# A change to a kernel

A Trainium2 kernel in raw Bass. Each change is traced through the code before it is run; then its result is given, and at the end why.

## The inputs

From the reference program:

~~~python
D_MODEL = 1024
BATCH = 1
SEQ = 1024
DEPTH = 2
DEC_BATCH = 8
DEC_SEQ = 8
PAST_LEN = 2048
PAGE_SIZE = 128
N_EVEN = (DEPTH + 1) // 2
N_ODD = DEPTH // 2
HEAD_DIM = 64
NSA_HEADS = 8
NSA_KV_HEADS = 2
NSA_GROUP = NSA_HEADS // NSA_KV_HEADS
CMP_BLOCK = 64
SEL_BLOCK = CMP_BLOCK
CMP_HIDDEN = 64
SEL_TOPK = 16
NSA_WINDOW = 512
SEL_FORCE = 1.0e4
SSM_HEADS = 8
SSM_HEAD_DIM = 64
SSM_D_INNER = SSM_HEADS * SSM_HEAD_DIM
SSM_GROUPS = 2
SSM_STATE = 128
SSM_CONV = 4
SSM_CHUNK = 128
SSM_CONV_DIM = SSM_D_INNER + 2 * SSM_GROUPS * SSM_STATE
SWA_HEADS = 16
SWA_KV_HEADS = 2
SWA_GROUP = SWA_HEADS // SWA_KV_HEADS
SWA_WINDOW = 128
FFN_HIDDEN = -(-8 * D_MODEL // (3 * 256)) * 256
Q_BLK = 128
RMS_EPS = 1e-6
NSA_WIDTH = NSA_HEADS * HEAD_DIM
NSA_KV_WIDTH = 2 * NSA_KV_HEADS * HEAD_DIM
EVEN_SPLITS = (NSA_WIDTH, NSA_KV_WIDTH, NSA_KV_WIDTH, NSA_KV_WIDTH, 3 * NSA_HEADS, SSM_D_INNER, SSM_CONV_DIM, SSM_HEADS)
EVEN_PROJ = sum(EVEN_SPLITS)
F32 = jnp.float32
~~~

The reference program's inputs, by name, type and shape:

~~~text
x_prompt: float32 [1, 1024, 1024]
x_sample: float32 [8, 8, 1024]
cache_nsa_cmp_kv: float32 [1, 160, 128, 2, 2, 64]
cache_nsa_slc_kv: float32 [1, 160, 128, 2, 2, 64]
state_nsa_win_kv: float32 [1, 8, 512, 2, 2, 64]
state_ssm: float32 [1, 8, 8, 64, 128]
state_ssm_conv: float32 [1, 8, 3, 1024]
state_swa_kv: float32 [1, 8, 128, 2, 2, 64]
page_table: int32 [8, 16]
norm_mix: float32 [2, 1024]
norm_ffn: float32 [2, 1024]
norm_final: float32 [1024]
w_in_even: float32 [1, 1024, 2848]
w_out_even: float32 [1, 1024, 1024]
cmp_pe_k: float32 [1, 64, 64]
cmp_w1_k: float32 [1, 64, 64, 64]
cmp_w2_k: float32 [1, 64, 64]
cmp_pe_v: float32 [1, 64, 64]
cmp_w1_v: float32 [1, 64, 64, 64]
cmp_w2_v: float32 [1, 64, 64]
ssm_conv_w: float32 [1, 4, 1024]
ssm_conv_b: float32 [1, 1024]
ssm_dt_bias: float32 [1, 8]
ssm_a_log: float32 [1, 8]
ssm_d: float32 [1, 8]
ssm_norm: float32 [1, 512]
w_in_odd: float32 [1, 1024, 1280]
w_out_odd: float32 [1, 1024, 1024]
swa_sinks: float32 [1, 16]
w_gate_up: float32 [2, 1024, 5632]
w_down: float32 [2, 2816, 1024]
~~~

## The kernel

This version passes the check below. Parts that the changes do not touch are left out, as marked.

~~~python
from contextlib import ExitStack
import numpy as np
import concourse.bass as bass
from concourse import mybir
F32 = mybir.dt.float32
F32R = mybir.dt.float32r
I32 = mybir.dt.int32
ALU = mybir.AluOpType
ACT = mybir.ActivationFunctionType
AX_X = mybir.AxisListType.X
P = 128
HALF = 64
# ... lines 13 to 16 left out
DL = 8
TS = NB * DL
T = SEQ + TS
# ... lines 20 to 23 left out
NPAGE = PAST // PAGE
ALLPAGES = NB * NPAGE
HD = 64
G = 2
# ... lines 28 to 72 left out
def constants():
# ... lines 74 to 77 left out
    s0, s1 = slopes(G * R0), slopes(G * R1)
# ... lines 79 to 84 left out
    c["bias_swa"] = np.stack([np.where((d1 >= 0) & (d1 <= WIN1), -s1[g * R1 + r] * d1, NEG)
# ... lines 86 to 101 left out
    dn = t[:, None, None] - (j % DL)[None, None]
    c["dec_new"] = np.where(own & (dn >= 0), -sl[:, None, None] * dn, NEG)
# ... lines 104 to 110 left out
    sl1 = s1[g1 * R1 + r1]
# ... lines 112 to 114 left out
    dn = t[:, None, None] - (j % DL)[None, None]
    c["swa_new"] = np.where(own & (dn >= 0), -sl1[:, None, None] * dn, NEG)
# ... lines 117 to 142 left out
        self.engine, self.sem, self.n = engine, sem, 0
# ... lines 144 to 147 left out
def build(nc, d, const):
    ctx = ExitStack()
    with ctx:
# ... lines 151 to 153 left out
        def sem(name):
            if name not in sems:
                sems[name] = ctx.enter_context(nc.semaphore(name))
            return sems[name]
        x0, h0, kv0, q0, z0, b0, w0 = 0, 8704, 17408, 24536, 28888, 33240, 42160
        c0, d0, e0 = h0 + KC * T, h0 + 2 * KC * T, h0 + 3 * KC * T
# ... lines 160 to 166 left out
        spots = rounded(h0, [f"spot{k}" for k in range(3 * KC)], [T] * 3 * KC)
# ... lines 168 to 173 left out
        arena = sb("arena", [P, ARENA])
        def at(start, *shape, parts=P):
            size = int(np.prod(shape))
            v = arena[0:parts, start:start + size]
            if len(shape) == 2:
                v = v.rearrange("p (a b) -> p a b", a=shape[0])
            if len(shape) == 3:
                v = v.rearrange("p (a b c) -> p a b c", a=shape[0], b=shape[1])
            if len(shape) == 4:
                v = v.rearrange("p (a b c e) -> p a b c e", a=shape[0], b=shape[1], c=shape[2])
            return v
        xT = at(x0, KC, T)
        hT = at(h0, KC, T)
# ... lines 187 to 196 left out
        spot_b, spot_d = ([at(o + k * T, T, 1)[:, :, 0] for k in range(KC)] for o in (h0, d0))
# ... lines 198 to 214 left out
        cst = sb("cst", [P, 2 * 368])
# ... lines 216 to 218 left out
        sinks = sb("sinks", [P, R1, G])
# ... lines 220 to 224 left out
        small = sb("small", [P, 64])
# ... lines 226 to 231 left out
        unit_free = [sem("unit_free0"), sem("unit_free1")]
# ... lines 233 to 313 left out
        class Engine:
            def __init__(self, e, ns, chain):
                self.e, self.ns, self.stage, self.panel, self.seen = e, ns, 0, 0, [0, 0]
                self.dense = 0
                self.chain = Chain(e, sem(f"chain_{chain}")) if chain else None
# ... lines 319 to 348 left out
        BATCH = ((0, 80), (80, ALLPAGES))
# ... lines 350 to 369 left out
        pe_hid = cst[:, 712:714]
        acc = [at(kv0 + k * T, T, 1)[:, :, 0] for k in range(2)]
        causal, causal8 = cst[:, 0:128], cst[0:TS, 128:192]
        own_seq, last_tok = cst[0:TS, 192:200], cst[0:TS, 200:264]
        conv_pack = cst[:, 264:264 + XC * 27].rearrange("p (c k) -> p c k", c=XC)
        kcp, vcp = cst[:, 480:480 + PCB], cst[:, 496:624]
        adt = cst[:, 624:624 + NT * SH].rearrange("p (i h) -> p i h", h=SH)
        dt_bias, a_exp = cst[:, 696:704], cst[:, 704:712]
# ... lines 378 to 385 left out
        m_de = [small[:, 8 * k:8 * k + 8] for k in range(2)]
        m_all = [small[:, 16 + 8 * k:24 + 8 * k] for k in range(2)]
# ... lines 388 to 413 left out
        def load(e, name, after=None):
# ... lines 415 to 430 left out
        rs_flat = rstd[:].rearrange("p a b -> p (a b)")[:, 0:T]
# ... lines 432 to 482 left out
        class Evict:
            def __init__(self, e, act):
                self.e, self.act, self.n = e, act, 0
            def __call__(self, count=1):
                for _ in range(count):
# ... lines 488 to 493 left out
                    copy = nc.scalar.copy if self.act else nc.vector.tensor_copy
# ... lines 495 to 498 left out
                    if kind == "kv":
                        n = tile_n(i)
                        dst = kvt[0:n, i, (u - 1) * 256:u * 256] if u else cmp_raw[:, i] if i < PT else cmp_new
                        if u == 0:
                            copy(gd[0:n, i], src[0:n, WCOL:WCOL + 32])
                        copy(dst, src[0:n, 0:WCOL]).then_inc(done, 1)
                    elif kind == "q":
                        nc.scalar.mul(qT[:, u, a:b], src, HD ** -0.5).then_inc(done, 1)
                    elif kind == "z":
                        copy(zT[:, u, a:b], src).then_inc(done, 1)
                    elif b > SEQ:
                        copy(xbc[:, u, XPAD + a:XPAD + SEQ], src[:, 0:SEQ - a])
                        copy(tail[:, u, :, XPAD:], src[:, SEQ - a:].rearrange("p (b t) -> p b t", b=NB)).then_inc(done, 1)
                    else:
                        copy(xbc[:, u, XPAD + a:XPAD + b], src).then_inc(done, 1)
# ... lines 514 to 614 left out
        def front_dve(dve, E):
            v, ch = nc.vector, E.chain
# ... lines 617 to 620 left out
            v.tensor_copy(sinkx.rearrange("p (h t) -> p h t", t=DL),
                          row40[0:1, 0:16].unsqueeze(2).to_broadcast([1, 16, DL])).then_inc(sem("front_dve"), 1)
            step_wait(dve, "pe", "sink_row")
            v.tensor_copy(cols[:], ps[:, 6, 0:84])
            v.tensor_scalar(sinks[:], ps[:, 6, 128:144].rearrange("p (g r) -> p r g", g=G), -1.0, None, ALU.mult)
# ... lines 626 to 633 left out
            for step in range(NT + 2):
                if step < NT:
# ... lines 636 to 639 left out
                    ch(v.reciprocal(rtok[0:n, i:i + 1], rtok[0:n, i:i + 1]))
                    v.tensor_scalar(xn[i % 2][0:n], xin[i][0:n], rtok[0:n, i:i + 1], None, ALU.mult)\
                        .then_inc(sem("x_normed"), 1)
                if 1 <= step <= NT:
                    i, n = step - 1, tile_n(step - 1)
                    dve.wait_ge(sem("normed_tr"), i + 1)
                    for h in range(2):
                        g = cols[:, gain("mix") + 4 * h:gain("mix") + 4 * h + 4]
                        mm = v.tensor_tensor(hT[:, 4 * h:4 * h + 4, toks(i)],
                                             ps[:, h, 0:4 * n].rearrange("p (c t) -> p c t", c=4),
                                             g.unsqueeze(2).to_broadcast([P, 4, n]), ALU.mult)
# ... lines 651 to 678 left out
        def softplus_dve(dve, E):
            v, ch = nc.vector, E.chain
            x, e, e2, s = soft
            dt = dtok[:, :, 0:8]
            ch(v.tensor_tensor(x, gd[:, :, 24:32], dt_bias.unsqueeze(1).to_broadcast([P, NT, SH]), ALU.add))
# ... lines 684 to 688 left out
            ch(v.reciprocal(e2, e2))
# ... lines 690 to 696 left out
            v.scalar_tensor_tensor(out=adt, in0=dt, scalar=-1.0, in1=a_exp.unsqueeze(1).to_broadcast([P, NT, SH]),
# ... lines 698 to 703 left out
        def taps_dve(dve, E, c):
# ... lines 705 to 710 left out
            for k in range(1, CONV):
# ... lines 712 to 714 left out
                if k < CONV - 1:
                    E.chain(i)
# ... lines 717 to 729 left out
        def values_dve(dve, E, batch):
            s0, s1 = BATCH[batch][0] // NPAGE, BATCH[batch][1] // NPAGE
            step_wait(dve, "pe", f"values{batch}")
            for k, s in enumerate(range(s0, s1, 4)):
                e = min(s + 4, s1)
                i = nc.vector.tensor_copy(vc[:, s:e, :], ps[0:NCB, 2 + k, 0:(e - s) * P].rearrange("p (b c) -> p b c", b=e - s))
            i.then_inc(sem("front_dve"), 1)
        def front_act(act, E):
# ... lines 738 to 741 left out
            def root(i):
                n = tile_n(i)
                x_loaded(act, i)
                E.chain(nc.scalar.activation(sq_junk[0:n], xin[i][0:n], ACT.Square, accum_out=rtok[0:n, i:i + 1]))
# ... lines 746 to 748 left out
            for step in range(NT + 2):
                if step < NT:
                    i, n = step, tile_n(step)
                    act.wait_ge(sem("raw_tr"), i + 1)
                    for h in range(2):
                        mm = nc.scalar.copy(xraw[:, 4 * h:4 * h + 4, toks(i)],
# ... lines 755 to 761 left out
            nc.scalar.activation(a_exp, a_exp, ACT.Exp)
            step_wait(act, "dve", "abs_dt")
            nc.scalar.activation(soft[1], soft[1], ACT.Exp, scale=-1.0).then_inc(sem("front_act"), 1)
# ... lines 765 to 795 left out
        def lay_rows(E, dst, src):
            E.chain(nc.gpsimd.tensor_copy(by_element(dst), src.rearrange("p i (k g e) -> p (i k) g e", k=2, g=G)))
# ... lines 798 to 862 left out
        def page_loads(e, pool_view, slot, first, count, semaphore):
            pages = [e.value_load(table[0:1, first + i:first + i + 1], min_val=0, max_val=159) for i in range(count)]
            for i, page in enumerate(pages):
                e.dma_start(slot(i), page_of(pool_view, page)).then_inc(semaphore, 16)
# ... lines 867 to 903 left out
        def ssm_pe(pe, E, piece):
            def before(c):
# ... lines 906 to 915 left out
                if c == PT:
                    nc.tensor.matmul(ps[0:TS, 1, 320:328], last_tok, dtok[0:TS, PT, 8:16], start=True, stop=True)
                    for h in range(SH):
                        j = h // 2
                        nc.tensor.matmul(ps[h % 2 * HD:(h % 2 + 1) * HD, 1, 448 + 8 * j:456 + 8 * j],
                                         adt[0:TS, PT, h:h + 1].to_broadcast([TS, HD]), own_seq, start=True, stop=True)
                for h in range(SH):
                    mm = nc.tensor.matmul(ps[:, 2 + h // 4, (h % 4) * n:(h % 4 + 1) * n],
                                          adt[0:n, c, h:h + 1].to_broadcast([n, P]), causal if c < PT else causal8,
# ... lines 925 to 998 left out
        def ssm_dve(dve, E):
            v, ch = nc.vector, E.chain
            def operands(c):
# ... lines 1002 to 1006 left out
                v.tensor_tensor(m_xdt[s][0:n], ps[0:n, 0].rearrange("p (h e) -> p h e", h=SH),
                                dtok[0:n, c, 0:8].unsqueeze(2).to_broadcast([n, SH, HD]), ALU.mult)
                if c == PT:
                    v.tensor_tensor(m_de[s][0:n], ps[0:n, 1, 320:328], dtok[0:n, c, 8:16], ALU.subtract)
                v.tensor_tensor(m_cb[s][0:n, :, 0:n], ps[0:n, 1, 256:512].rearrange("p (g t) -> p g t", g=G)[:, :, 0:n],
                                (causal if c < PT else causal8).unsqueeze(1).to_broadcast([n, G, n]), ALU.mult)
                for g in range(G):
                    ac = ps[0:n, 2 + g, 0:4 * n].rearrange("p (h t) -> p h t", h=4)
                    dt = dtok[0:n, c, 8 + 4 * g:12 + 4 * g]
                    if c < PT:
                        v.tensor_tensor(m_de[s][0:n, 4 * g:4 * g + 4], ac[:, :, n - 1], dt, ALU.subtract)
                    i = v.tensor_tensor(m_seg[s][0:n, 4 * g:4 * g + 4, 0:n], ac, dt.unsqueeze(2).to_broadcast([n, 4, n]),
                                        ALU.subtract)
# ... lines 1020 to 1023 left out
                v.tensor_tensor(m_xw[s][0:n], m_xdt[s][0:n], m_de[s][0:n].unsqueeze(2).to_broadcast([n, SH, HD]), ALU.mult)
                if c < PT:
                    ch(v.tensor_copy(m_all[s], m_eac[s][:, :, n - 1]))
                for g in range(G):
                    e = m_eac[s][:, 4 * g:4 * g + 4, 0:n]
                    v.tensor_tensor(e, e, xc[:, 6 + g, t].unsqueeze(1).to_broadcast([P, 4, n]), ALU.mult)
                dve.wait_ge(sem("ssm_l"), k + 1)
                for g in range(G):
                    e = m_seg[s][0:n, 4 * g:4 * g + 4, 0:n]
                    i = v.tensor_tensor(e, e, m_cb[s][0:n, g, 0:n].unsqueeze(1).to_broadcast([n, 4, n]), ALU.mult)
# ... lines 1034 to 1040 left out
            def state_and_output(c):
# ... lines 1042 to 1044 left out
                else:
                    ch(v.tensor_tensor(m_st[:], m_st[:], m_all[(c + 1) % 2].unsqueeze(2).to_broadcast([P, SH, HD]), ALU.mult))
# ... lines 1047 to 1051 left out
            for g in range(G):
                i = v.tensor_tensor(m_bd[g], m_bt[0][0:TS, g].unsqueeze(1).to_broadcast([TS, NB, SN]),
                                    own_seq.unsqueeze(2).to_broadcast([TS, NB, SN]), ALU.mult)
            i.then_inc(sem("front_dve"), 1)
            for j in range(4):
                dve.wait_ge(sem("s_new_mm"), j + 1)
                for b in range(NB):
                    i = v.scalar_tensor_tensor(out=s0_in[:, b, j], in0=s0_in[:, b, j],
                                               scalar=small[:, 32 + 8 * j + b:33 + 8 * j + b],
# ... lines 1061 to 1084 left out
        def scores_max_dve(dve, E):
            v, ch = nc.vector, E.chain
# ... lines 1087 to 1090 left out
            v.tensor_tensor(s3, s3, cm.unsqueeze(2).to_broadcast([P, 64, PCB]), ALU.subtract).then_inc(sem("front_dve"), 1)
        def scores_p_dve(dve, E):
            v, ch = nc.vector, E.chain
# ... lines 1094 to 1097 left out
            ch(v.reciprocal(cden, cden))
# ... lines 1099 to 1102 left out
            v.tensor_tensor(s3, s3, cden.unsqueeze(2).to_broadcast([P, 64, PCB]), ALU.mult).then_inc(sem("front_dve"), 1)
        def ssm_act(act, E, evict):
            def operands(c):
# ... lines 1106 to 1108 left out
                if c == PT:
                    nc.scalar.activation(small[:, 32:64], ps[:, 1, 448:480], ACT.Exp)
                nc.scalar.copy(m_bt[s][0:n], ps[0:n, 1, 0:256].rearrange("p (g e) -> p g e", g=G))
                for g in range(G):
                    i = nc.scalar.activation(m_eac[s][:, 4 * g:4 * g + 4, 0:n],
                                             ps[:, 2 + g, 0:4 * n].rearrange("p (h t) -> p h t", h=4), ACT.Exp)
                i.then_inc(sem("ssm_act"), 1)
                nc.scalar.activation(m_de[s][0:n], m_de[s][0:n], ACT.Exp).then_inc(sem("ssm_de"), 1)
                act.wait_ge(sem("ssm_min"), k + 1)
                nc.scalar.activation(m_seg[s][0:n, :, 0:n], m_seg[s][0:n, :, 0:n], ACT.Exp).then_inc(sem("ssm_l"), 1)
            operands(PT)
            evict(2)
            for b in range(NB):
# ... lines 1122 to 1124 left out
                nc.scalar.copy(s0t, ps[:, 4 * (1 - b % 2)]).then_inc(sem("s0t_ready"), 1)
# ... lines 1126 to 1128 left out
            for c in range(PT):
# ... lines 1130 to 1132 left out
                if c == 3:
                    step_wait(act, "dve", "kc_max")
                    nc.scalar.activation(sc, sc, ACT.Exp).then_inc(sem("front_act"), 1)
# ... lines 1136 to 1154 left out
        cm, cden = cst[:, 264:328], cst[:, 328:392]
        kS, kW = at(h0, 1, T)[:, 0], at(h0 + T, 1, T)[:, 0]
        bias_s = at(h0 + 2 * T, G, SEQ)
        bias_w = at(h0 + 2 * T + 2048, G, WIN0 + P)
        sp3 = [at(s, G, SEQ) for s in (h0 + 2 * T + 3328, w0, w0 + 2048)]
        pt2 = [at(s, G, PT, P) for s in (40112, w0 + 4096)]
        ob = [at(h0 + 2 * T + 5376 + k * 256, 2, P) for k in range(2)]
        knew = at(16768, 2, TS)
        negm, scal = small[:, 0:8], small[:, 16:24]
        fac = [rstd[:].rearrange("p a b -> p (a b)")[:, 256 * k:256 * (k + 1)] for k in range(2)]
        den4 = [small[:, 24 + 4 * k:28 + 4 * k] for k in range(4)]
# ... lines 1166 to 1187 left out
        def attn_pool(pool, E):
# ... lines 1189 to 1192 left out
            for ri in range(len(UNITS) // 2):
# ... lines 1194 to 1196 left out
                E.chain(nc.gpsimd.tensor_tensor(ob[ri % 2][:, 0], ob[ri % 2][:, 0], ob[ri % 2][:, 1], ALU.add))
# ... lines 1198 to 1203 left out
        def attn_pe(pe, E):
# ... lines 1205 to 1268 left out
            def factors(ri):
                pe.wait_ge(sem("at_s"), ri + 1)
                for br in range(2):
                    for g in range(G):
                        k = 4 * (ri % 2) + 2 * br + g
                        mm = nc.tensor.matmul(ps[g * HD:(g + 1) * HD, 6 + ri % 2, (2 + br) * P:(3 + br) * P],
                                              scal[:, k:k + 1].to_broadcast([P, HD]), ident[:], start=True, stop=True)
# ... lines 1276 to 1297 left out
        def copy_chunk(e, copy, u, c, g):
# ... lines 1299 to 1303 left out
            copy(pt2[u % 2][:, g, j:n], ps[:, 4 + g, 0:(n - j) * P].rearrange("p (j t) -> p j t", j=n - j))\
                .then_inc(sem(f"at_copied{g}"), 1)
        def attn_dve(dve, E):
            v, ch = nc.vector, E.chain
            dve.wait_ge(sem("kt_tr"), 1)
            v.tensor_copy(kS[:], ps[:, 0:3].rearrange("p b c -> p (b c)")[:, 0:T])
            v.tensor_tensor(vbd, ps[:, 2, 256:384].unsqueeze(1).to_broadcast([P, R0, P]), cmp_diag, ALU.mult)\
# ... lines 1311 to 1328 left out
            def factor_rows(ri):
# ... lines 1330 to 1334 left out
                ch(v.reciprocal(s, den4[ri % 4]))
                s4 = s.rearrange("p (b g) -> p b g", b=2)
                gt = gates[:, i].rearrange("p (g r k) -> p k g r", g=G, r=R0)[:, 1:3, :, r]
                v.tensor_tensor(s4, s4, gt, ALU.mult).then_inc(sem("at_s"), 1)
# ... lines 1339 to 1381 left out
        def attn_act(act, E):
            act.wait_ge(sem("kt_tr"), 2)
            nc.scalar.copy(kW, ps[:, 3:6].rearrange("p b c -> p (b c)")[:, 0:T]).then_inc(sem("kt_w"), 1)
            n_units = len(UNITS)
            def expo(u, g):
# ... lines 1387 to 1390 left out
                if ri >= 4:
                    act.wait_ge(sem("at_s"), ri - 3)
                nc.scalar.activation(sp3[u % 3][:, g, 0:n], sp3[u % 3][:, g, 0:n], ACT.Exp, scale=-1.0,
                                     bias=negm[:, m:m + 1], accum_out=den4[ri % 4][:, k:k + 1]).then_inc(sem("at_exp"), 1)
            def base(ri):
                r, i, _ = UNITS[2 * ri]
                act.wait_ge(sem("at_cmp"), ri + 1)
                nc.scalar.copy(oN[:, r, toks(i)], ps[:, 6 + ri % 2, 256:384]).then_inc(sem("at_base"), 1)
            def factors(ri):
# ... lines 1400 to 1402 left out
                nc.scalar.copy(fac[ri % 2], ps[:, 6 + ri % 2, 2 * P:4 * P]).then_inc(sem("at_fac"), 1)
            for step in range(1, n_units + 5):
# ... lines 1405 to 1408 left out
                for c in range(2):
                    if step <= n_units:
                        expo(step - 1, c)
                    if 2 <= step < n_units + 2 and c < len(chunks(step - 2)):
                        copy_chunk(act, nc.scalar.copy, step - 2, c, 1)
# ... lines 1414 to 1424 left out
        def halves(places, keys, vals, pages):
            at_k, at_v = ([places[slot] + half * P for slot, half in which] for which in (keys, vals))
# ... lines 1427 to 1437 left out
        kt = [at(h0 + k * 2560, NPAGE + 4, P) for k in range(2)]
# ... lines 1439 to 1457 left out
        ob_dec = [cst[:, k * P:(k + 1) * P] for k in range(2)]
# ... lines 1459 to 1646 left out
        def copy_keys(act, p, j):
            for b in (2 * p, 2 * p + 1):
# ... lines 1649 to 1652 left out
                nc.scalar.copy(kt[b % 2][:, 4 * j:4 * j + 4], ps[:, 6 + k % 2].rearrange("p (a b) -> p a b", a=4))\
                    .then_inc(sem("dt_cp_act"), 1)
        def copy_probs(e, copy, which, bp):
            for j in range(6):
# ... lines 1657 to 1663 left out
                if j < 5:
                    i = copy(pts[:, 4 * j:4 * j + 4], b4)
                else:
                    copy(ptx[:, 0:2], b4[0:TS, 0:2])
                    i = copy(ptx[0:NCB, 2], b4[0:NCB, 2])
                i.then_inc(sem(f"dt_cp_{which}"), 1)
        def dec_act(act, E):
            DS_PART = ((0, 16), (16, NCB + 1))
            def exp_selected(bp, k):
# ... lines 1673 to 1675 left out
                nc.scalar.activation(ds[:, a:b], ds[:, a:b], ACT.Exp, scale=-1.0, bias=small[:, 0:1],
                                     accum_out=small[:, 2 + 4 * k:3 + 4 * k])
            def exp_window(bp):
                act.wait_ge(sem("dt_m"), 2 * bp + 2)
                nc.scalar.activation(dw, dw, ACT.Exp, bias=small[:, 1:2], accum_out=small[:, 3:4])\
# ... lines 1681 to 1683 left out
            nc.scalar.activation(pc, pc, ACT.Exp).then_inc(sem("dt_ce"), 1)
# ... lines 1685 to 1694 left out
            copy_probs(act, nc.scalar.copy, "act", 0)
            act.wait_ge(sem("dt_dve"), 1)
            E.chain(nc.scalar.activation(rs_flat, rs_flat, ACT.Ln, scale=1.0 / SX, bias=eps_c[:]))
            nc.scalar.activation(rs_flat, rs_flat, ACT.Exp, scale=-0.5).then_inc(sem("dt_ce"), 1)
            for p in range(2, NPAIR):
# ... lines 1700 to 1708 left out
                copy_probs(act, nc.scalar.copy, "act", p - 1)
# ... lines 1710 to 1713 left out
            copy_probs(act, nc.scalar.copy, "act", 3)
            copy_out(act, 3)
        def copy_out(act, bp):
            k = dgroups.index(("o", bp, 0))
            act.wait_ge(sem("dt_tr"), k + 1)
            for b in (2 * bp, 2 * bp + 1):
                for g in range(G):
# ... lines 1721 to 1723 left out
                    i = nc.scalar.copy(oN[half, :, t0:t0 + DL],
                                       ps[half, 6 + k % 2, c:c + 32].rearrange("p (r t) -> p r t", r=R0))
            i.then_inc(sem("dt_cp_act"), 1)
        def dec_dve(dve, E):
            v, ch = nc.vector, E.chain
            dve.wait_ge(sem("z_total"), 1)
            dve.wait_ge(sem("at_o"), len(UNITS) // 2)
            for k, (a, b) in enumerate(SPLIT):
                i = v.tensor_copy(rs_flat[:, a:b], ps[:, 2 + k, 0:b - a])
# ... lines 1733 to 1735 left out
            m4, d4 = small[:, 8:12], small[:, 12:16]
            v.memset(strided(RA, (NCB + 1, NCB)), 0.0)
            ch(v.tensor_tensor(pc, ps[:, 0, 0:P].rearrange("p (b n) -> p b n", b=4),
                               dec_cmp.unsqueeze(1).to_broadcast([P, 4, NCB]), ALU.add))
            ch(v.tensor_reduce(m4, pc, AX_X, ALU.max))
            v.tensor_tensor(gp, ps[:, 1, 0:96].rearrange("p (b n) -> p b n", b=4),
                            pick.unsqueeze(1).to_broadcast([P, 4, 24]), ALU.mult)
            v.tensor_tensor(pc, pc, m4.unsqueeze(2).to_broadcast([P, 4, NCB]), ALU.subtract).then_inc(sem("dt_dve"), 1)
# ... lines 1744 to 1747 left out
            ch(v.reciprocal(d4, d4))
            v.tensor_tensor(pc, pc, d4.unsqueeze(2).to_broadcast([P, 4, NCB]), ALU.mult).then_inc(sem("dt_dve"), 1)
# ... lines 1750 to 1752 left out
            v.tensor_tensor(pc, pc, grow[:, :, 0:1].to_broadcast([P, 4, NCB]), ALU.mult)
            dve.wait_ge(sem("dt_dve"), 4)
            def read_chunk(j):
                dve.wait_ge(sem("dt_qk"), j + 1)
                return v.tensor_tensor(ds[:, 8 * j:8 * j + 8], ps[:, j].rearrange("p (a c) -> p a c", c=BLK),
                                       dec_off.unsqueeze(1).to_broadcast([P, 8, BLK]), ALU.add)
# ... lines 1759 to 1766 left out
            v.tensor_tensor(sel_bd, imp.unsqueeze(1).to_broadcast([P, 4, NCB]),
                            pair_own.unsqueeze(2).to_broadcast([P, 4, NCB]), ALU.mult).then_inc(sem("dt_dve"), 1)
# ... lines 1769 to 1773 left out
            def finish(bp):
                o = ob_dec[bp % 2]
                dve.wait_ge(sem("dt_pv"), bp + 1)
                ch(v.tensor_scalar(o, ps[:, 5, P:2 * P], small[:, 4:5], None, ALU.mult))
                ch(v.scalar_tensor_tensor(out=o, in0=ps[:, 5, 2 * P:3 * P], scalar=small[:, 5:6], in1=o, op0=ALU.mult, op1=ALU.add))
                v.tensor_tensor(o, o, ps[:, 5, 3 * P:], ALU.add).then_inc(sem("dt_ob"), 1)
            for bp in range(NB // 2):
# ... lines 1781 to 1792 left out
                if bp:
                    v.tensor_tensor(ds[:, 0:NCB], ps[:, 0:4].rearrange("p a (b c) -> p (a b) c", c=BLK),
                                    dec_off.unsqueeze(1).to_broadcast([P, NCB, BLK]), ALU.add)
                    v.tensor_tensor(dw[:, 0:WIN0], ps[:, 4], dec_win, ALU.add).then_inc(sem("dt_read"), 1)
                dve.wait_ge(sem("dt_read"), 2 * bp + 2)
                if bp == 0:
                    ch(v.tensor_tensor(selb[:, :, 0:NCB], selb[:, :, 0:NCB], dec_blk.unsqueeze(1).to_broadcast([P, 4, NCB]),
                                       ALU.add))
                v.tensor_tensor_reduce(ds, ds, selb[:, bp].unsqueeze(2).to_broadcast([P, NCB + 1, BLK]), -1.0, -NEG,
                                       ALU.add, ALU.min, small[:, 0:1]).then_inc(sem("dt_m"), 1)
                ch(v.tensor_reduce(small[:, 1:2], dw, AX_X, ALU.max))
                v.tensor_scalar(small[:, 1:2], small[:, 1:2], -1.0, None, ALU.mult).then_inc(sem("dt_m"), 1)
                if bp == 1:
                    dve.wait_ge(sem("dt_ce"), 2)
                for j in ((), (0, 1), (2,), (3,))[bp]:
                    v.scalar_tensor_tensor(out=zT[:, j], in0=zT[:, j], in1=rs_flat, scalar=cols[:, gain("ssm") + j:gain("ssm") + j + 1],
# ... lines 1809 to 1812 left out
                ch(v.tensor_tensor(small[:, 2:3], small[:, 2:3], small[:, 6:7], ALU.add))
                ch(v.reciprocal(small[:, 4:6], small[:, 2:4]))
                ch(v.tensor_tensor(small[:, 4:6], small[:, 4:6], grow[:, bp, 1:3], ALU.mult))
# ... lines 1816 to 1819 left out
        def split_weights(pool, E, count):
            for _ in range(count):
# ... lines 1822 to 1833 left out
                E.chain(nc.gpsimd.tensor_copy(w_hi[s], raw))
                nc.gpsimd.tensor_tensor(lo, raw, w_hi[s].bitcast(F32), ALU.subtract).then_inc(w_split, 1)
# ... lines 1836 to 1843 left out
        def split_unit(pe, E, s, n, w_of, x_of, before=None):
# ... lines 1845 to 1854 left out
        def lead_pair(pe, E, w_of, x_of, before, between=None):
# ... lines 1856 to 1901 left out
        def late_sums_pe(pe, E, tokens=False):
# ... lines 1903 to 1911 left out
        def sums_act(act, E):
            act.wait_ge(sem("sums"), E.after("sums", 2) + 1)
            E.chain(nc.scalar.activation(rs_flat[:, 0:SEQ], ps[:, 6:8].rearrange("p b c -> p (b c)"), ACT.Ln,
                                         scale=1.0 / D_MODEL, bias=eps_c[:]))
            nc.scalar.activation(rs_flat[:, 0:SEQ], rs_flat[:, 0:SEQ], ACT.Exp, scale=-0.5).then_inc(sem("rs_done"), 1)
            act.wait_ge(sem("sums"), E.count["sums"])
            E.chain(nc.scalar.activation(rs_flat[:, SEQ:], ps[:, 6, 0:TS], ACT.Ln, scale=1.0 / D_MODEL, bias=eps_c[:]))
            nc.scalar.activation(rs_flat[:, SEQ:], rs_flat[:, SEQ:], ACT.Exp, scale=-0.5).then_inc(sem("rs_done"), 1)
        def token_sums_act(act, E):
            act.wait_ge(sem("token_sums"), E.after("token_sums") + 1)
            nc.scalar.activation(rtok[:, 0:PT], ps[:, 7, 0:PT], ACT.Ln, scale=1.0 / D_MODEL, bias=eps_c[:])
            E.chain(nc.scalar.activation(rtok[0:TS, PT:], ps[0:TS, 7, PT:NT], ACT.Ln, scale=1.0 / D_MODEL, bias=eps_c[0:TS]))
            nc.scalar.activation(rtok[:, 0:PT], rtok[:, 0:PT], ACT.Exp, scale=-0.5)
            nc.scalar.activation(rtok[0:TS, PT:], rtok[0:TS, PT:], ACT.Exp, scale=-0.5).then_inc(sem("rtok_done"), 1)
# ... lines 1926 to 1934 left out
        def residual_dve(dve, E, g0=None, split=True, at_once=False, back=False):
            v = nc.vector
            def add_square(u):
                dve.wait_ge(sem("x_sq"), E.after("x_sq") + 1)
                if u:
                    E.chain(v.tensor_tensor(acc_sq, acc_sq, sq_part, ALU.add))
# ... lines 1941 to 1944 left out
            def low(u):
                dve.wait_ge(sem("h_hi"), E.after("h_hi") + 1)
                v.scalar_tensor_tensor(out=h_lo[u], in0=xT[:, u], scalar=cols[:, g0 + u:g0 + u + 1],
                                       in1=h_hi[u].bitcast(F32), op0=ALU.mult, op1=ALU.subtract).then_inc(sem("h_lo"), 1)
# ... lines 1949 to 1983 left out
        def out_act(act, E, l):
            for k in range(OUT_FIRST[l], KC):
                act.wait_ge(sem("o_hi"), l * KC + k)
                nc.scalar.copy(o_hi[l][k], o_of[l](k)).then_inc(sem("o_hi"), 1)
        def out_dve(dve, E, l):
            for k in range(OUT_FIRST[l], KC):
# ... lines 1990 to 1992 left out
                nc.vector.tensor_tensor(o_lo[l][k], o, o_hi[l][k].bitcast(F32), ALU.subtract).then_inc(sem("o_lo"), 1)
        def ffn_pe(pe, E, final=False):
# ... lines 1995 to 2028 left out
        def ffn_act(act, E):
            sums_act(act, E)
            for kind, k, _ in FSTEPS:
                if kind == "up":
# ... lines 2033 to 2035 left out
                    nc.scalar.copy(a_hi[k % FG], a_raw[k % FG]).then_inc(sem("hidden_hi"), 1)
        def ffn_dve(dve, E, g0, split):
            v = nc.vector
            for kind, k, e in FSTEPS:
                if kind == "up":
# ... lines 2041 to 2044 left out
                    for j, (p, q) in enumerate(SPLIT):
                        i = v.tensor_tensor(a[:, p:q], ps[:, j, 0:q - p], rs_flat[:, p:q], ALU.mult)
# ... lines 2047 to 2055 left out
                    v.tensor_tensor(a, a, rs_flat, ALU.mult).then_inc(sem("hidden_raw"), 1)
                    dve.wait_ge(sem("hidden_hi"), E.after("hidden_hi") + 1)
                    v.tensor_tensor(a_lo[k % FG], a, a_hi[k % FG].bitcast(F32), ALU.subtract).then_inc(sem("hidden_split"), 1)
# ... lines 2059 to 2070 left out
                    if r == 0:
                        lead_pair(pe, E, lambda s, k: [w[:, k, s * P:(s + 1) * P] for w in (hi, lo)], h_of_split, first,
                                  lambda s: late_sums_pe(pe, E, True) if s else sums_pe(pe, E))
                    for s in range(2 if r else 0):
                        c = slice(s * P, (s + 1) * P)
                        split_unit(pe, E, s, KC, lambda k: (hi[:, k, c], lo[:, k, c]), h_of_split)
                    panel_used(E, 1)
                    if r == 2:
                        pe.wait_ge(sem("rtok_done"), 1)
                        keys1_pe(pe, range(PT))
                    if r == 4:
                        pe.wait_ge(sem("kt1"), 1)
                        keys1_pe(pe, (PT,))
                    continue
                for i in range(NT):
                    s, t, n = i % 2, toks(i), tile_n(i)
                    E.unit_start(s)
                    for k in range(KC):
                        for m, (x, w) in enumerate(((h_hi, hi), (h_lo, hi), (h_hi, lo))):
                            mm = nc.tensor.matmul(ps[0:n, 3 * s, 0:WCOL], x[k][:, t], w[:, k], start=k == 0 and m == 0,
                                                  stop=k == KC - 1 and m == 2)
                    mm.then_inc(unit_ready[s], 1)
                panel_used(E, 0)
        def keys1_pe(pe, tiles):
            for i in tiles:
                n = tile_n(i)
                mm = nc.tensor.transpose(ps[:, 6 + i // 4 % 2, (i % 4) * P:(i % 4) * P + n], kvt1[0:n, i, 0:P], ident[0:n, 0:n])
            mm.then_inc(sem("kt1_tr"), 1)
        def proj1_act(act, E):
            sums_act(act, E)
            token_sums_act(act, E)
            E.pass_unit(0)
            for i in range(0, NT, 2):
                E.unit_wait(0)
                n = tile_n(i)
                nc.scalar.activation(kvt1[0:n, i], ps[0:n, 0, 0:WCOL], ACT.Copy, scale=rtok[0:n, i:i + 1])\
                    .then_inc(unit_free[0], 1)
            act.wait_ge(sem("kt1_tr"), 1)
            nc.scalar.copy(kT1[:, 0:SEQ], ps[:, 6:8].rearrange("p b c -> p (b c)")).then_inc(sem("kt1"), 1)
            act.wait_ge(sem("kt1_tr"), 2)
            nc.scalar.copy(kT1[:, SEQ:], ps[:, 6, 0:TS]).then_inc(sem("kt1"), 1)
        def proj1_dve(dve, E):
            v = nc.vector
            dve.wait_ge(sem("rs_done"), E.after("rs_done", 2) + 2)
            dve.wait_ge(sem("rtok_done"), 1)
            for kind, r in Q_UNITS:
                if kind == "q":
                    for s in range(2):
                        E.unit_wait(s)
                        for j, (a, b) in enumerate(SPLIT):
                            i = v.scalar_tensor_tensor(out=qT1[:, r + s, a:b], in0=ps[:, 3 * s + j, 0:b - a],
                                                       scalar=HD ** -0.5, in1=rs_flat[:, a:b], op0=ALU.mult, op1=ALU.mult)
                        i.then_inc(unit_free[s], 1)
                    continue
                for i in range(1, NT, 2):
                    E.unit_wait(1)
# ... lines 2127 to 2139 stand in the diff
        kb1 = pd1 = at(wd0 + KC * WCOL, NB, P)
        raw1 = at(wd0 + 3 * KC * WCOL, NB, 256)
        buf1 = at(e0 + NT * 256 + T, 1, WIN1)[:, 0]
        loads["bias1_in"] = [(bias1, const["bias_swa"]), (buf1, const["swa_buf"])]
        loads["raw1_in"] = [(raw1, d["state_swa_kv"][0].rearrange("b p a g e -> p b (a g e)")), (new1, const["swa_new"])]
        SAMPLE_AT = {3: "turn", 6: "old", 8: "new", 18: "probs", 20: "probs_new", 25: "values"}
        SAMPLE_EXP, SAMPLE_SUM = 11, 13
        items = []
        for u in range(len(U1)):
            while len(items) in SAMPLE_AT:
                items.append((SAMPLE_AT[len(items)], None))
            items.append(("unit", u))
        POS = {kind: n for n, (kind, _) in enumerate(items) if kind != "unit"}
        N1 = len(items)
        ATTN_END = {"qk": len(UNITS), "exp": 2 * len(UNITS), "pv": len(UNITS), "ot": len(UNITS) // 2,
                    "oT": len(UNITS) // 2, "o": len(UNITS) // 2, "s": len(UNITS) // 2}
        def after_attn(e, name, n):
            e.wait_ge(sem(f"at_{name}"), ATTN_END[name] + n)
        def unit_at(n):
            return items[n][1] if 0 <= n < N1 else None
        def slot(n):
            return ps[:, 2 * (n % 2):2 * (n % 2) + 2]
        def eight(two):
            return two.rearrange("p a (b t) -> p (a b) t", t=P)
        def swa_pe(pe, E):
            pe.wait_ge(sem("kt1"), 2)
            pe.wait_ge(unit_free[0], E.seen[0])
            pe.wait_ge(unit_free[1], E.seen[1])
            for n in range(N1 + 4):
                if n < N1:
                    if n >= 2:
                        pe.wait_ge(sem("sw_scored"), n - 1)
                    kind, u = items[n]
                    if kind == "unit":
                        r, i2 = U1[u]
                        for k in range(4):
                            i, g = 2 * i2 + k // 2, k % 2
                            half = slice(g * HD, (g + 1) * HD)
                            o = P if i == 0 else 0
                            c = (k // 2) * 2 * P
                            mm = nc.tensor.matmul(slot(n)[:, g, c + o:c + 2 * P],
                                                  qT1[half, r, toks(i)], kT1[half, (i - 1) * P + o:(i + 1) * P],
                                                  start=True, stop=True)
                    else:
                        mm = sample_pe(pe, kind, eight(slot(n)), slot(n)[:, 0])
                    mm.then_inc(sem("at_qk"), 1)
                u = unit_at(n - 2)
                if u is not None:
                    r, i2 = U1[u]
                    after_attn(pe, "exp", u + 1)
                    for ii in range(2):
                        if u:
                            pe.wait_ge(sem(f"sw_copied{ii}"), u)
                        for k in range(4):
                            g, j = k // 2, k % 2
                            if i2 == 0 and ii == 0 and j == 0:
                                continue
                            mm = nc.tensor.transpose(ps[:, 4 + ii, k * P:(k + 1) * P],
                                                     s1[u % 3][:, 2 * ii + g, j * P:(j + 1) * P], ident[:])
                        mm.then_inc(sem("sw_tr"), 1)
                u = unit_at(n - 3)
                if u is not None:
# ... lines 2202 to 2206 left out
                    for ii in range(2):
                        i = 2 * i2 + ii
                        js = (1,) if i == 0 else (0, 1)
                        for j in js:
                            for g in range(G):
                                mm = nc.tensor.matmul(ps[g * HD:(g + 1) * HD, 6 + u % 2, ii * P:(ii + 1) * P],
                                                      kvt1[:, i - 1 + j, P + g * HD:P + (g + 1) * HD],
                                                      pt1[u % 2][:, ii * 4 + g * 2 + j], start=j == js[0], stop=j == 1)
                    mm.then_inc(sem("at_pv"), 1)
                    after_attn(pe, "s", u + 1)
                    for ii in range(2):
                        for g in range(G):
                            k = 2 * ii + g
                            mm = nc.tensor.matmul(ps[g * HD:(g + 1) * HD, 6 + u % 2, (2 + ii) * P:(3 + ii) * P],
                                                  den6[u % 6][:, k:k + 1].to_broadcast([P, HD]), ident[:], start=True, stop=True)
                    mm.then_inc(sem("at_ot"), 1)
        def sample_pe(pe, kind, to8, bank):
            if kind == "turn":
                loaded(pe, "raw1_in")
            if kind == "old":
                pe.wait_ge(sem("sd_pool"), 1)
                pe.wait_ge(sem("sw_scored"), POS["turn"] + 1)
            if kind == "probs":
                pe.wait_ge(sem("sd_pool"), 3)
            if kind == "values":
                pe.wait_ge(sem("sw_scored"), POS["probs_new"] + 1)
            for b in range(NB):
                if kind == "turn":
                    mm = nc.tensor.transpose(to8[:, b], raw1[:, b, 0:P], ident[:])
                elif kind == "old":
                    mm = nc.tensor.matmul(to8[:, b], qbd1[:, b], kb1[:, b], start=True, stop=True)
                elif kind == "new":
                    mm = nc.tensor.matmul(bank[:, b * TS:(b + 1) * TS], qbd1[:, b], kT1[:, SEQ:], start=True, stop=True)
                elif kind == "probs":
                    mm = nc.tensor.transpose(to8[:, b], sd1[:, b, 0:P], ident[:])
                elif kind == "probs_new":
                    mm = nc.tensor.transpose(to8[0:TS, b], sd1[:, b, P:], ident[:])
                else:
                    nc.tensor.matmul(to8[:, b], raw1[:, b, P:], pd1[:, b], start=True, stop=False)
                    mm = nc.tensor.matmul(to8[:, b], kvt1[0:TS, PT, P:], pn1[:, b], start=False, stop=True)
            return mm
        def swa_copy(e, copy, u, ii):
            e.wait_ge(sem("sw_tr"), 2 * u + ii + 1)
            if u >= 2:
                after_attn(e, "pv", u - 1)
            src = ps[:, 4 + ii].rearrange("p (k t) -> p k t", k=4)
            dst = pt1[u % 2][:, 4 * ii:4 * ii + 4]
            if U1[u][1] == 0 and ii == 0:
                src, dst = src[:, 1::2], dst[:, 1::2]
            copy(dst, src).then_inc(sem(f"sw_copied{ii}"), 1)
        def swa_dve(dve, E):
            v, ch = nc.vector, E.chain
            loaded(dve, "bias1_in")
            def finish(u):
                r, i2 = U1[u]
                after_attn(dve, "pv", u + 1)
                after_attn(dve, "oT", u + 1)
                v.tensor_tensor(oT1[:, r, 256 * i2:256 * (i2 + 1)], ps[:, 6 + u % 2, 0:256], fac1[u % 2], ALU.mult)\
                    .then_inc(sem("at_o"), 1)
            for n in range(N1 + 4):
                u = unit_at(n - 3)
                if u is not None:
                    swa_copy(dve, v.tensor_copy, u, 0)
                u = unit_at(n - 2)
# ... lines 2271 to 2278 stand in the diff
                    ch(v.tensor_reduce(dn, sd1, AX_X, ALU.add))
                    ch(v.tensor_tensor(dn, dn, es, ALU.add))
                    v.reciprocal(dn, dn).then_inc(sem("sd_dve"), 1)
                if n >= N1 or items[n][0] != "unit":
                    if unit_at(n - 4) is not None:
                        finish(unit_at(n - 4))
                if n >= N1:
                    continue
                kind, u = items[n]
                after_attn(dve, "qk", n + 1)
                if kind != "unit":
# ... lines 2290 to 2296 stand in the diff
                    ch(v.tensor_scalar(bias1, bias1, 0.5, None, ALU.mult))
# ... lines 2298 to 2309 stand in the diff
            v, ch = nc.vector, E.chain
            if kind == "turn":
                i = v.tensor_copy(kb1, from8)
            elif kind == "old":
                loaded(dve, "raw1_in")
                i = v.tensor_tensor(sd1[:, :, 0:P], from8, buf1.unsqueeze(1).to_broadcast([P, NB, P]), ALU.add)
            elif kind == "new":
                i = v.tensor_tensor(sd1[:, :, P:], bank.rearrange("p (b t) -> p b t", b=NB), new1, ALU.add)
            elif kind == "probs":
                i = v.tensor_copy(pd1, from8)
            elif kind == "probs_new":
                i = v.tensor_copy(pn1, from8[0:TS])
            else:
                for g in range(G):
                    half = slice(g * HD, (g + 1) * HD)
                    src = from8[half].rearrange("p b (g r t) -> p b g r t", g=G, r=R1)
                    for b4 in range(2):
                        dst = oT1[half, :, SEQ + 32 * b4:SEQ + 32 * (b4 + 1)].rearrange("p r (b t) -> p b r t", b=4)
                        i = v.tensor_copy(dst, src[:, 4 * b4:4 * b4 + 4, g])
            i.then_inc(sem("sw_scored"), 1)
            if kind == "new":
                dve.wait_ge(sem("sw_scored"), POS["new"] + 1)
                m, es = small[:, 48:56], small[:, 56:64]
                ch(v.tensor_reduce(m, sd1, AX_X, ALU.max))
                ch(v.tensor_scalar(m, m, sink_col[:], None, ALU.max))
                v.tensor_scalar(es, m, -1.0, sink_col[:], ALU.mult, ALU.add).then_inc(sem("sd_dve"), 1)
        def swa_act(act, E):
            for n in range(N1 + 4):
                u = unit_at(n - 3)
                if u is not None:
                    swa_copy(act, nc.scalar.copy, u, 1)
                u = unit_at(n - 4)
                if u is not None:
                    after_attn(act, "ot", u + 1)
                    if u >= 2:
                        after_attn(act, "o", u - 1)
                    nc.scalar.copy(fac1[u % 2], ps[:, 6 + u % 2, 256:512]).then_inc(sem("at_oT"), 1)
                if n == SAMPLE_EXP:
                    act.wait_ge(sem("sd_pool"), 2)
                    nc.scalar.activation(small[:, 56:64], small[:, 56:64], ACT.Exp)
                    nc.scalar.activation(sd1, sd1, ACT.Exp).then_inc(sem("sd_act"), 1)
# ... lines 2351 to 2360 stand in the diff
                                                 bias=neg1[u % 3][:, k:k + 1], accum_out=den6[u % 6][:, k:k + 1])
                    i.then_inc(sem("at_exp"), 1)
            act.wait_ge(sem("sw_scored"), N1)
            after_attn(act, "o", len(U1))
        def swa_pool(pool, E):
            pool.wait_ge(sem("kt1"), 2)
            store(pool, rows(d["swa_prompt"][0, 0]), kvt1[:, PT - 1])
            for b in range(NB):
                store(pool, rows(d["swa_sample"][0, b])[WIN1 - DL:], kvt1[b * DL:(b + 1) * DL, PT])
            after_attn(pool, "qk", 1)
            E.chain(nc.gpsimd.memset(qbd1, 0.0))
            for g in range(G):
                half = slice(g * HD, (g + 1) * HD)
                i = nc.gpsimd.tensor_copy(qbd1[half, :, g * HD:(g + 1) * HD].rearrange("p b (r t) -> p b r t", r=R1),
                                          qT1[half, :, SEQ:].rearrange("p r (b t) -> p b r t", b=NB))
            i.then_inc(sem("sd_pool"), 1)
            pool.wait_ge(sem("sd_dve"), 1)
            for b in range(0, NB, 2):
                i = nc.gpsimd.tensor_tensor(sd1[:, b:b + 2], sd1[:, b:b + 2],
                                            small[:, 48 + b:50 + b].unsqueeze(2).to_broadcast([P, 2, WIN1 + TS]), ALU.subtract)
            i.then_inc(sem("sd_pool"), 1)
            pool.wait_ge(sem("sd_dve"), 2)
            for b in range(0, NB, 2):
                i = nc.gpsimd.tensor_tensor(sd1[:, b:b + 2], sd1[:, b:b + 2],
                                            small[:, 8 + b:10 + b].unsqueeze(2).to_broadcast([P, 2, WIN1 + TS]), ALU.mult)
            i.then_inc(sem("sd_pool"), 1)
            pool.wait_ge(sem("sw_scored"), POS["values"] + 1)
            pool.wait_ge(stored, 16 * stores[0])
            O_PARTS = [(a, min(a + 272, T)) for a in range(0, T, 272)]
            for r in range(OUT_FIRST[1]):
                after_attn(pool, "o", (r + 1) * (PT // 2))
                nc.gpsimd.tensor_copy(o_hi[1][r], oT1[:, r]).then_inc(sem("o_hi"), 1)
                pool.wait_ge(sem("o_hi"), KC + r + 1)
                for a, b in O_PARTS:
                    i = nc.gpsimd.tensor_tensor(o_lo[1][r][:, a:b], oT1[:, r, a:b], o_hi[1][r][:, a:b].bitcast(F32), ALU.subtract)
                i.then_inc(sem("o_lo"), 1)
        FIN = ((0, 3 * P), (3 * P, 6 * P), (6 * P, T))
        FIN_BANKS = ((4, 5), (6, 3))
        OUT_AFTER = (3, 5, 7)
        sq2 = [blocks[:, 3 * P * k:3 * P * (k + 1)] for k in range(2)]
        yo = [at(c0 + k * D_MODEL, D_MODEL, 1)[:, :, 0] for k in range(NT)]
        def fin_tiles(j):
            return range(3 * j, 3 * j + 3)
        def fin_roots(j):
            return [(P, slice(3 * j, min(3 * j + 3, PT)))] + ([(TS, slice(PT, NT))] if j == 2 else [])
        def final_pe(pe, E, n, w_of, x_of, made):
            sums0 = E.after("acc_done", len(FIN))
            def sums(j):
                pe.wait_ge(sem("acc_done"), sums0 + j + 1)
                if j:
                    pe.wait_ge(sem("rtok_done"), 1 + j)
                for i in fin_tiles(j):
                    mm = nc.tensor.matmul(ps[0:tile_n(i), 7, i:i + 1], acc_sq[:, toks(i)], ones[:, 0:1], start=True, stop=True)
                mm.then_inc(sem("token_sums"), 1)
            def turn_out(i):
                n = tile_n(i)
# ... lines 2417 to 2460 left out
        def final_dve(dve, E):
# ... lines 2462 to 2473 left out
            def roots(j):
                dve.wait_ge(sem("fin_root"), j + 1)
                for n, c in fin_roots(j):
                    i = v.reciprocal(rtok[0:n, c], rtok[0:n, c])
# ... lines 2478 to 2594 left out
        def _(sp):
# ... lines 2596 to 2631 left out
            sp.wait_ge(sem("sw_scored"), POS["values"] + 1)
# ... lines 2633 to 2656 left out
~~~

## The check

Each version is built for the chip and then run in the instruction-level simulator with its race detector on. The run must end, and the outputs must be finite and agree with the reference within bounds. A version can fail by a data race, a semaphore race, a deadlock, NaN or inf, wrong values, a read of memory that it has not written, or a refusal by the build. The simulator fills memory that was never written with NaN and refuses most reads of bytes that still belong to an earlier tile.

## Change 1, to the kernel above

~~~diff
--- before.py
+++ after.py
@@ -2127,13 +2127,12 @@
                     v.tensor_scalar(kvt1[:, i], ps[:, 3, 0:WCOL], rtok[:, i:i + 1], None, ALU.mult).then_inc(unit_free[1], 1)
                 E.pass_unit(0, (NT + 1) // 2)
         bias1 = at(acc0, 4, 2 * P)
-        s1 = [at(h0 + k * 1024, 4, 2 * P) for k in range(3)]
-        pt1 = [at(h0 + 3072 + k * 1024, 8, P) for k in range(2)]
-        fac1 = [at(h0 + 5120 + k * 256, 2 * P, 1)[:, :, 0] for k in range(2)]
+        s1 = [at(h0 + k * 1028, 4, 2 * P + 1) for k in range(3)]
+        pt1 = [at(h0 + 3088 + k * 1024, 8, P) for k in range(2)]
+        fac1 = [rs_flat[:, 2 * P * k:2 * P * (k + 1)] for k in range(2)]
         U1 = [(r, i2) for r in range(R1) for i2 in range(PT // 2)]
         neg1 = [small[:, 16 * k:16 * k + 4] for k in range(3)]
-        sink1 = [small[:, 16 * k + 4:16 * k + 8] for k in range(3)]
-        den6 = [cst[:, 8 * k:8 * k + 8] for k in range(6)]
+        den6 = [cst[:, 4 * k:4 * k + 4] for k in range(6)]
         sd1 = at(h0 + 5632, NB, WIN1 + TS)
         qbd1, pn1 = at(h0 + 7168, NB, P), at(h0 + 7168, NB, P, parts=TS)
         new1 = at(h0 + 8192, NB, TS)
@@ -2271,8 +2270,7 @@
                 if u is not None:
                     after_attn(dve, "exp", u + 1)
                     dn = den6[u % 6]
-                    ch(v.tensor_tensor(dn[:, 0:4], dn[:, 0:4], dn[:, 4:8], ALU.add))
-                    v.reciprocal(dn[:, 0:4], dn[:, 0:4]).then_inc(sem("at_s"), 1)
+                    v.reciprocal(dn, dn).then_inc(sem("at_s"), 1)
                 if n == SAMPLE_SUM:
                     m, es, dn = small[:, 48:56], small[:, 56:64], small[:, 8:16]
                     dve.wait_ge(sem("sd_act"), 1)
@@ -2290,7 +2288,7 @@
                     sample_dve(dve, E, kind, eight(slot(n)), slot(n)[:, 0])
                     continue
                 r, i2 = U1[u]
-                s, ng, sk = s1[u % 3], neg1[u % 3], sink1[u % 3]
+                s, ng = s1[u % 3], neg1[u % 3]
                 if u >= 3:
                     dve.wait_ge(sem("sw_tr"), 2 * u - 4)
                 if r % 2 == 0 and r and i2 == 0:
@@ -2298,12 +2296,9 @@
                 for k in range(4):
                     i, g = 2 * i2 + k // 2, k % 2
                     o, c = P if i == 0 else 0, (k // 2) * 2 * P
-                    mm = v.tensor_tensor_reduce(s[:, k, o:], slot(n)[:, g, c + o:c + 2 * P], bias1[:, 2 * (r % 2) + g, o:], -1.0,
+                    mm = v.tensor_tensor_reduce(s[:, k, o:2 * P], slot(n)[:, g, c + o:c + 2 * P], bias1[:, 2 * (r % 2) + g, o:], -1.0,
                                                 sinks[:, r, g:g + 1], ALU.add, ALU.min, ng[:, k:k + 1])
                 mm.then_inc(sem("sw_scored"), 1)
-                dve.wait_ge(sem("sw_scored"), n + 1)
-                v.tensor_tensor(sk.rearrange("p (i g) -> p i g", i=2), ng.rearrange("p (i g) -> p i g", i=2),
-                                sinks[:, r].unsqueeze(1).to_broadcast([P, 2, 2]), ALU.subtract).then_inc(sem("sw_m"), 1)
                 if unit_at(n - 4) is not None:
                     finish(unit_at(n - 4))
         def sample_dve(dve, E, kind, from8, bank):
@@ -2351,10 +2346,11 @@
                 u = unit_at(n - 1)
                 if u is not None:
                     r, i2 = U1[u]
-                    act.wait_ge(sem("sw_m"), u + 1)
+                    E.chain(nc.scalar.copy(s1[u % 3][:, :, 2 * P].rearrange("p (i g) -> p i g", i=2),
+                                           sinks[:, r].unsqueeze(1).to_broadcast([P, 2, 2])))
+                    act.wait_ge(sem("sw_scored"), n)
                     if u >= 6:
                         after_attn(act, "ot", u - 5)
-                    nc.scalar.activation(den6[u % 6][:, 4:8], sink1[u % 3], ACT.Exp)
                     for k in range(4):
                         o = P if i2 == 0 and k < 2 else 0
                         i = nc.scalar.activation(s1[u % 3][:, k, o:], s1[u % 3][:, k, o:], ACT.Exp, scale=-1.0,
~~~

### Trace

1. The hunks in order.
 - `s1`: three buffers of `(4, 257)` at stride 1028. `pt1` moves to `h0 + 3088`. `fac1` moves from the arena into `rs_flat`.
 - `sink1` goes. `den6` shrinks from 8 to 4 columns of `cst` each.
 - `swa_dve`, `unit_at(n - 2)`: the add of two denominator halves goes, and the reciprocal covers four columns.
 - `swa_dve`, scoring: the output becomes `s[:, k, o:2 * P]`. The subtract, its wait and the semaphore `sw_m` go.
 - `swa_act`: a chained copy of `sinks` into column 256 of `s1`, then a wait on `sw_scored` for `n`. The separate sink exponential goes.

2. Layout. The `s1` slots start at h0+0, h0+1028 and h0+2056 and end at h0+3084. `pt1` takes h0+3088 to h0+5136, and `sd1` starts at h0+5632. Nothing overlaps. `fac1` takes `rs_flat` columns 0:256 and 256:512, and the row is `T` = 1024 + 64 = 1088 long. The layout is sound.

3. Values. `sinks` holds minus the sink (`-1.0, None, ALU.mult`). The reduce gives ng = min(-score, -sink) = -m. The exponential uses scale -1 and bias ng, so column 256 gives exp(sink - m), the same as the old `sink1` term. The slice `o:` now ends at 257, for o = 128 as well, so `accum_out` includes the sink exactly once. The reciprocal of four columns is then the full denominator. The arithmetic closes.

4. Shapes of the copy. `s1[..][:, :, 2 * P]` is [P, 4] with step 257, viewed as [P, 2, 2]. The source is [P, 1, 2] broadcast to [P, 2, 2]. Index k = 2i + g matches `sinks[:, r, g:g + 1]`. Both are fp32 in SBUF, and later dims step within the partition. ScalarE reads and writes SBUF, so the operands are legal. The transposes read only columns up to 256, so column 256 never reaches `pt1`.

5. Is the copy complete before the exponential reads it? The Trainium skill's VectorE page reports stale same-engine reads without a semaphore, for a ScalarE result too. `E.chain` is wrapped around the copy, the same device that guards the read-after-write in `sums_act`. Its body is left out. That use closes the dependency as far as printed.

6. Is `sw_scored` a sound replacement for `sw_m`? Each item adds one on the DVE, unit or sample. At trip n the unit is item n-1, whose increment brings the count to n. First trip: n = 1, u = 0, wait for 1. Item 3 is "turn" and item 4 is unit 3, so trip 5 waits for 5. Last unit: item N1-1, trip N1, wait for N1. The increment sits on the last of the four reduces in one in-order engine. That wait is right.

7. Reuse of `neg1` and `den6`. The DVE rewrites `neg1[u % 3]` after `sw_tr` reaches 2u-4, which is both transposes of unit u-3. The PE issued those after `after_attn(pe, "exp", ...)` for that unit, so its bias reads are over. For `den6`, ACT waits on `ot` for u-5, meaning unit u-6 was consumed. Both close.

8. `fac1` in `rs_flat`. The last shown readers are the DVE's `scalar_tensor_tensor` lines in `proj1_dve`. ACT's first write waits on `ot` for unit 0, which follows `s` and hence the DVE's swa work after those reads. Reuse waits on `o` for u-1. This closes.

9. Reuse of column 256 on later trips. Slot u%3 was last touched by the exponential of unit u-3, which sits at item n-4 or earlier when u is item n-1. ACT has by then run `swa_copy` for that unit and waited on `sw_tr`, which the PE raised only after its `at_exp`. Steady state is ordered.

10. First trips of the copy: what orders it after the earlier owners of those bytes? At n = 0, no branch of `swa_act` has a unit. At n = 1, `unit_at(-2)` and `unit_at(-3)` are None, and the first ACT work is the copy into h0+256, +513, +770 and +1027. The line `act.wait_ge(sem("sw_scored"), n)` stands after it. The last waits before it are those of `proj1_act`: `act.wait_ge(sem("kt1_tr"), 2)`, then the `kT1` copy.

11. Where is the PE when `kt1_tr` reaches 2? The second `keys1_pe` call is under `if r == 4`. The q units go in pairs (`qT1[:, r + s]`), and `swa_pe` reads r up to `R1` - 1. With 16 heads and 2 groups that is 8 rows, so r = 6 is still to come. Those `split_unit` calls read `h_of_split`, that is `h_hi` and `h_lo`. `kt1_tr` = 2 therefore does not cover them.

12. Do those operands lie under `s1`? The printed `spots` start at h0, 24 of `T` words each, covering h0, c0 and d0. `h_hi` and `h_lo` need 16 of them. `qT1` needs another 8 × 1088 words and is live throughout swa, so it cannot sit in the h0 area that swa uses as scratch. The exact assignment is left out. If `qT1` occupies c0 or d0, `h_hi` or `h_lo` must occupy h0, and the columns of slot 0 fall in spot 0, which every q unit reads over all tokens.

13. The old code confirms the need for a guard by its own lines. The first writer of `s1` was the DVE after `after_attn(dve, "qk", n + 1)`, hence after every projection matmul on the in-order PE. ACT touched `s1` only after `sw_m`. The new copy alone bypasses that. The chain wait covers the copy itself, not the PE's r = 6 reads. A wait placed between `proj1_act` and `swa_act` in the left-out engine block could still cover it; none is printed.

14. The same trip also writes column 256 while the DVE may write columns up to 256 of that slot. These are disjoint bytes, so no fault follows there.

15. Weighing. The arithmetic, layout, counts and later slot reuse all hold. The one fault is ACT's first write at n = 1 (and likely n = 2, before its own `sw_scored` wait but after that of n = 1, which does order it). At n = 1 it is unordered against the PE's r = 6 reads of the h operands. A race detector reports that before any wrong q value is compared. The remaining doubt is the unseen placement of `h_hi`/`h_lo` and an unseen wait. The forecast is a data race.

Verdict before the run: it fails with a data race (chance of passing: 17 in 100).

### Result

The version failed with a data race.

~~~text
RaceCondition: Single-core race (core 0)
WRITE(arena) without proper synchronization with prior op READ(spot0) which is PE instruction #9762, but this WRITE is only synchronized with PE instructions through #9761.
Prior Instruction I-11018 :  PE Matmult wait:S[unit_free0]>=58 out=[dt.float32@ps_set:[[4096, 128], [1, 368]]] in=[dt.float32r@spot0_set:[[1088, 128], [1, 368]], dt.float32r@w_hi1_set:[[2048, 128], [1, 128]]] start_tensor_calc=True stop_tensor_calc=False tile_size=(128, 128) tile_position=(0, 0) 
Current Instruction I-19439 : ACT TensorCopy out=[dt.float32@arena_set+8960:[[48304, 128], [257, 4]]] in=[dt.float32@sinks_set:[[16, 128], [0, 2], [1, 2]]]  update:S[chain_act]++1
~~~

## Trying a fix

Steps 10 to 13 found this fault: ACT's `TensorCopy` at `arena` 8960, which is h0 = 8704 plus 256, with step 257 is the copy of `sinks`. It overtakes PE #9762, a `Matmult` reading `spot0`. The `sw_scored` wait must precede the copy.

~~~diff
--- before.py
+++ after.py
@@ -2347,7 +2347,7 @@
                 if u is not None:
                     r, i2 = U1[u]
+                    act.wait_ge(sem("sw_scored"), n)
                     E.chain(nc.scalar.copy(s1[u % 3][:, :, 2 * P].rearrange("p (i g) -> p i g", i=2),
                                            sinks[:, r].unsqueeze(1).to_broadcast([P, 2, 2])))
-                    act.wait_ge(sem("sw_scored"), n)
                     if u >= 6:
                         after_attn(act, "ot", u - 5)
~~~

At n = 1 the count 1 follows the DVE's reduce for item 0, which waited for the first `at_qk`, issued by the PE after its projection matmuls. The copy is then ordered after the read of `spot0`. No count changes, and the DVE's increment for item n-1 needs nothing from ACT's trip n, so no deadlock is added. The remaining risk is a hidden fault in `fac1` over `rs_flat` or in a left-out line. Chance of passing: 88 in 100.

The patched version failed with a data race.

~~~text
RaceCondition: Single-core race (core 0)
WRITE(arena) without proper synchronization with prior op READ(arena) which is DVE instruction #1449, but this WRITE is only synchronized with DVE instructions through #1444.
Prior Instruction I-22633 : DVE TENSOR_TENSOR_REDUCE_ADD_MIN out=[dt.float32@arena_set+10246:[[48304, 128], [1, 256]], dt.float32@small_set+18:[[64, 128], [1, 1]]] in=[dt.float32@ps_set+256:[[4096, 128], [1, 256]], dt.float32@arena_set+39136:[[48304, 128], [1, 256]], dt.float32@sinks_set+2:[[16, 128], [1, 1]], -1] isa_opcode=174 verify=True op_name=TENSOR_TENSOR_REDUCE_ADD_MIN rd1_en=True subdim=0 shape=CustomDveShape.TTSS imm2=0.0 row=1 perf_max=0 stateful=False 
[cut]
~~~

### A second try, on top of the first

The first fault is gone; its cause and patch were right, and another that it hid now shows. The message is cut before the write. The prior op is DVE #1449: `arena` 10246 is h0 + 1028 + 514, slot 1 with k = 2, and `sinks` offset 2 is r = 1. With `ps` offset 256, thus even n, that is unit 7, item 10. Its read at 39136 is `bias1`. The unsynchronised write is very likely item 11's halving of `bias1` for r = 2, unit 8. For that item `at_qk` implies only `sw_scored` = 10, through item 9, which fits #1444. Change 1 removed `dve.wait_ge(sem("sw_scored"), n + 1)`, which also guarded this same-engine overwrite. The repair needs item n-1 complete before the halving; waiting there for `n` serves r = 2, 4 and 6.

~~~diff
--- before.py
+++ after.py
@@ -2293,4 +2293,5 @@
                     dve.wait_ge(sem("sw_tr"), 2 * u - 4)
                 if r % 2 == 0 and r and i2 == 0:
+                    dve.wait_ge(sem("sw_scored"), n)
                     ch(v.tensor_scalar(bias1, bias1, 0.5, None, ALU.mult))
                 for k in range(4):
~~~

Items 0 to n-1 each add one to `sw_scored`, all on the DVE and earlier in its own order, so the wait ends and covers every reduce that reads the old `bias1`. The chain already guards the reads that follow. Slots of `s1` and `neg1` stay guarded by `sw_tr`, and the first run's reuse of `den6` raised nothing before unit 8. What remains is a later consumer in left-out lines that leaned on the removed wait. Chance of passing: 88 in 100.

The patched version passed the check.

The run confirms that the two waits together remove both reported races in the simulator; the patched version was not run on a chip. The patch keeps the change. The moved wait cures ACT's early write. It is needed before the copy on the first trip only: that wait also orders the first copies into the other two slots, and step 9 covers the reuse of all three, so on later trips it orders more than is needed. The second try's remark on `den6` is true of the first patched run, not of the run of change 1, which stopped at ACT's first copy. The halving's wait was not tested alone. The cut message does not name the second write; that it is the halving is inferred from the counts, and the second try, which adds only the wait before it, passed.

## Why change 1 failed

The rule that the messages state is that a write must be synchronized with the earlier read of the same bytes. The Trainium skill's overview calls unsynchronised access to the same memory a real hazard. A chip could put sink values into an operand that the remaining projections still read. Before the change ACT touched `s1` only after `sw_m`, which the DVE raised after `after_attn(dve, "qk", n + 1)`.

The second fault falls under the same rule within one engine. Program order alone did not satisfy the race detector for the halving of `bias1`, which overwrites what the previous reduces read. Nothing printed shows that a chip would go wrong there: the DVE takes its instructions in order, and this is an overwrite after a read, so the second wait may do no more than satisfy the check. Until the change, the DVE's own wait on `sw_scored` after each unit supplied that order.

The trace in hindsight. The forecast was right. Steps 10 to 13 decided it. Step 15 goes too far in calling this the one fault: step 1 lists the removed wait `dve.wait_ge(sem("sw_scored"), n + 1)`, but no later step asks what else on the DVE it ordered. The first try shows that it mattered, for with only the copy's wait moved the check stopped at a second race. Step 15's aside on n = 2 also contradicts itself: the wait of trip 1 already orders that copy.

Step 12 rested on a left-out assignment of the h operands; the message settles that the PE still reads `spot0` there. Step 13's doubt about an unseen wait between `proj1_act` and `swa_act` is settled too: none covers that read. Step 5 rested on the left-out body of `E.chain`; the patched version passes with that chain in place.

To carry over. When an engine gains a new first write into a reused scratch region, look at what it has waited on before that line in the first trip, and compare that with the last reads and writes of the region's earlier owner; a wait placed just after the write does not count. When a change removes a wait, list every later read and write that it ordered, on the waiting engine too.
